# A change to a kernel

A Trainium2 kernel in raw Bass. Each change is traced through the code before it is run; then its result is given, and at the end why.

## The inputs

From the reference program:

~~~python
D_MODEL = 2048
BATCH = 1
SEQ = 256
DEPTH = 2
N_MIXERS = 2
HGRN_EXPAND = 128
HGRN_HEADS = D_MODEL // HGRN_EXPAND
HGRN_F_DIM = HGRN_HEADS * HGRN_EXPAND
HGRN_I_DIM = D_MODEL
HGRN_HEAD_I = HGRN_I_DIM // HGRN_HEADS
CHUNK = 64
CONV_WIDTH = 3
D_FF = 5632
EPS = 1e-6
N_HGRN = (DEPTH + 1) // 2
N_SC = DEPTH // 2
kernel_name = "hgrn2_shortconv_interleaved_trunk"
_drawn_inputs = setup_inputs
def setup_inputs(seed: int = 0) -> dict:
    key = jax.random.key(seed)
    ks = jax.random.split(key, 16)
    f32 = jnp.float32
    def w(k, shape, fan_in):
        return jax.random.normal(k, shape, f32) * (fan_in ** -0.5)
    def gain(k, shape):
        return 1.0 + 0.02 * jax.random.normal(k, shape, f32)
    return {
        "x": jax.random.normal(ks[0], (BATCH, SEQ, D_MODEL), f32),
        "norm_mix": gain(ks[1], (DEPTH, D_MODEL)),
        "norm_ffn": gain(ks[2], (DEPTH, D_MODEL)),
        "hgrn_w_in": w(ks[3], (N_HGRN, D_MODEL, 2 * HGRN_F_DIM + 2 * HGRN_I_DIM), D_MODEL),
        "hgrn_lb_table": 0.1 * jax.random.normal(ks[4], (DEPTH + 1, HGRN_F_DIM), f32),
        "hgrn_out_norm": gain(ks[5], (N_HGRN, HGRN_I_DIM)),
        "hgrn_w_out": w(ks[6], (N_HGRN, HGRN_I_DIM, D_MODEL), HGRN_I_DIM),
        "sc_w_in": w(ks[7], (N_SC, D_MODEL, 3 * D_MODEL), D_MODEL),
        "sc_conv": w(ks[8], (N_SC, CONV_WIDTH, D_MODEL), CONV_WIDTH),
        "sc_w_out": w(ks[9], (N_SC, D_MODEL, D_MODEL), D_MODEL),
        "ffn_w_up": w(ks[10], (DEPTH, D_MODEL, 2 * D_FF), D_MODEL),
        "ffn_conv": w(ks[11], (DEPTH, CONV_WIDTH, 2 * D_FF), CONV_WIDTH),
        "ffn_w_down": w(ks[12], (DEPTH, D_FF, D_MODEL), D_FF),
        "final_norm": gain(ks[13], (D_MODEL,)),
    }
def setup_inputs(seed=0):
    import zlib
    import numpy as np
    out = dict(_drawn_inputs(seed))
    spreads = {}
    factors = {'hgrn_lb_table': 7.612, 'hgrn_out_norm': 3.49, 'final_norm': 7.726, 'norm_ffn': 5.137}
    for name, (base, spread) in spreads.items():
        noise = np.random.default_rng([zlib.crc32(name.encode()), seed]).standard_normal(out[name].shape)
        drawn = base * np.exp(spread * noise) if base else spread * noise
        out[name] = __import__('jax').numpy.asarray(drawn.astype(out[name].dtype))
    for name, factor in factors.items():
        out[name] = (out[name] * factor).astype(out[name].dtype)
    return out
~~~

## The kernel

This version passes the check below. Parts that the changes do not touch are left out, as marked.

~~~python
from contextlib import ExitStack
import concourse.bass as bass
from concourse import mybir
F32 = mybir.dt.float32
F32R = mybir.dt.float32r
U8 = mybir.dt.uint8
ALU = mybir.AluOpType
ACT = mybir.ActivationFunctionType
P = 128
D = 2048
T = 256
FF = 5632
TAPS = 3
EPS = 1e-6
DT = D // P
FT = FF // P
HEADS = 16
TG = 4
GC = TG * P
KC = 2
KW = 4
TW = 2
GW = TW * P
RING = 4
STAGES = 2
SETS = 2
# ... lines 27 to 30 left out
NORM_MIX, NORM_FFN, LB, OUT_NORM = 0, 2 * DT, 4 * DT, 7 * DT
SC_CONV = 8 * DT
FFN_CONV = SC_CONV + TAPS * DT
FFN_ROWS = 2 * TAPS * 2 * FT
PARS = FFN_CONV + FFN_ROWS
class Phase:
    def __init__(self, before, n, groups, k_tiles, scales=0, corrects=True, parts=2):
        self.n, self.groups, self.cpg, self.parts = n, groups, k_tiles // KC, parts
        self.cpi, self.api = groups * self.cpg, groups * parts
# ... lines 40 to 44 left out
        assert self.cpi % RING == 0 and self.c0 % RING == 0 and self.api % SETS == 0
    def steps(self, first, g):
        if self.parts == 1:
            order = [(0, k) for k in range(self.cpg)]
        elif first and g == 0 and self is HGRN_OUT:
            order = [(0, 0), (0, 1), (1, 0), (1, 1), (0, 2), (1, 2), (0, 3), (1, 3)]
        elif first and g == 0 and self.cpg == 8:
            order = [(0, 0), (0, 1), (1, 0), (0, 2), (1, 1), (0, 3), (1, 2), (1, 3)]
        else:
            order = [(part, k) for part in range(2) for k in range(self.cpg // 2)]
        last = self.cpg // self.parts - 1
        return [(part, k, k == 0, k == last) for part, k in order]
    def runs(self, first, g, end):
        single = self.parts == 1 or self is HGRN_IN and first and g == 0
        paired = 0 if single else self.cpg - RUN if self is HGRN_OUT and first and g == 0 else end
        return [range(k, k + RUN) for k in range(0, paired, RUN)] + [range(k, k + 1) for k in range(paired, end)]
HGRN_IN = Phase(None, 4, 4, DT, scales=3)
HGRN_OUT = Phase(HGRN_IN, 2, 2, DT)
UP0 = Phase(HGRN_OUT, 11, 2, DT, scales=2)
DOWN0 = Phase(UP0, 2, 2, FT, corrects=False, parts=1)
SC_IN = Phase(DOWN0, 2, 6, DT, scales=6)
SC_OUT = Phase(SC_IN, 2, 2, DT, corrects=False)
UP1 = Phase(SC_OUT, 11, 2, DT, scales=2)
DOWN1 = Phase(UP1, 2, 2, FT, corrects=False, parts=1)
CHUNKS = DOWN1.c0 + DOWN1.n * DOWN1.cpi
# ... lines 70 to 77 left out
WARM = 16
S_HGRN = S_RS_HGRN + 1
LEVEL, OUTPUT = range(2)
PLAN = [(2, LEVEL, -1), (3, LEVEL, 0), (5, LEVEL, 1), (6, LEVEL, 2), (8, LEVEL, 3), (10, LEVEL, 4),
        (12, LEVEL, 5), (13, LEVEL, 6), (15, LEVEL, 7), (17, OUTPUT, 0)]
V_GROUP = 2
LEAD = 2
HGRN_STAGES = len(PLAN)
RS_AT = 6
LATE_RS_AT = 8
S_RS_OUT = S_HGRN + HGRN_STAGES * HGRN_IN.n
S_RS_UP0 = S_RS_OUT + 1
# ... lines 90 to 96 stand in the diff
    if end > 2:
        with e.Fori(1, end) as i:
            body(i, False)
    elif end == 2:
        body(1, False)
    if peel_last:
        body(phase.n - 1, False)
def trunk(nc, x, parameters, hgrn_w_in, hgrn_w_out, sc_w_in, sc_w_out, ffn_w_up, ffn_w_down, final_norm, identity,
          level_masks, out):
    with ExitStack() as ctx:
        def sb(name, shape, dt=F32):
            return ctx.enter_context(nc.sbuf_tensor(name, shape, dt))
        def sem(name):
            return ctx.enter_context(nc.semaphore(name))
        with nc.sbuf_tensor("act", [P, FT, 2, T], F32R) as act:
            pass
        act_low = sb("act_low", [P, DT, 2, T], F32R)
        scratch_at = ExitStack()
        def scratch(name, shape, dt=F32):
            return scratch_at.enter_context(nc.sbuf_tensor(name, shape, dt))
# ... lines 117 to 125 left out
        x_mirror = scratch("x_mirror", [P, DT, 2, P], F32R)
        sq_mirror = scratch("sq_mirror", [P, 2, P])
        scratch_at.close()
        act_high = sb("act_high", [P, FT - DT, 2, T], F32R)
        h = sb("h", [P, DT, T])
        h_tok = scratch("h_tok", [P, T // P, D])
        final_w = scratch("final_w", [P, D])
        scratch_at.close()
        xn = sb("xn", [P, DT, 2, T], F32R)
# ... lines 135 to 138 left out
        ta = sb("ta", [P, TG, T])
        tb = sb("tb", [P, TG, T])
        sq_acc = sb("sq_acc", [P, 2, T])
        std = sb("std", [P, T + 2])
        rs = sb("rs", [P, T + 2])
        sq_tok = sb("sq_tok", [P, DT // TG, T // P])
# ... lines 145 to 153 left out
        acc = ctx.enter_context(nc.psum_tensor("acc", [P, SETS, TW, 2 * T], F32))
        side = ctx.enter_context(nc.psum_tensor("side", [P, STAGES, TG * T], F32))
# ... lines 156 to 160 left out
        x_loaded = [sem(f"x_loaded{n}") for n in range(DT // TG)]
        par_loaded = sem("par_loaded")
        conv_par_loaded = sem("conv_par_loaded")
        ident_loaded, masks_loaded = sem("ident_loaded"), sem("masks_loaded")
# ... lines 165 to 171 left out
        stage_done = sem("stage_done")
        stage_free = sem("stage_free")
# ... lines 174 to 180 left out
        h_ready = sem("h_ready")
        sq_ready = sem("sq_ready")
        sq_sum = sem("sq_sum")
        input_hi_ready = sem("input_hi_ready")
        xhi_ready = sem("xhi_ready")
        xn_ready = sem("xn_ready")
        mirror_ready = sem("mirror_ready")
        act_ready = sem("act_ready")
        var_ready = sem("var_ready")
        std_ready = sem("std_ready")
        gate_sig = sem("gate_sig")
        conv_ready = sem("conv_ready")
        silu_ready = sem("silu_ready")
# ... lines 194 to 199 stand in the diff
        y_ready = sem("y_ready")
        y_scale = sem("y_scale")
        y_tok_ready = sem("y_tok_ready")
        y_last_ready = sem("y_last_ready")
# ... lines 204 to 209 stand in the diff
            return tokens[..., ::-1]
        def at(i, per, first):
            return i * per + first
        def rows_of(phase, w, k, part, col):
            if phase.parts == 1:
                return w[k * KC * P:(k + 1) * KC * P, bass.ds(col, GC)].rearrange("(k p) n -> p k n", p=P)
            return w[k * KW * P:(k + 1) * KW * P, bass.ds(col + part * GW, GW)].rearrange("(k p) n -> p k n", p=P)
        def raw_slot(phase, c):
            if phase.parts == 1:
                return raw[:, c % RING].rearrange("p a n -> p (a n)").rearrange("p (k n) -> p k n", k=KC)
# ... lines 220 to 225 stand in the diff
                        for kk, (part, k, _, _) in enumerate(phase.steps(first, g)):
                            c = phase.c0 + g * phase.cpg + kk
                            if first and phase is HGRN_IN and g == 0 and kk in X_LOADED_BEFORE:
                                load_x(X_LOADED_BEFORE[kk])
                            if first and phase is HGRN_IN and (g, kk) == (0, LATE_PARAMETERS_BEFORE):
# ... lines 231 to 236 stand in the diff
                            sp.dma_start(raw_slot(phase, c), rows_of(phase, w, k, part, column(i, g))) \
                                .then_inc(w_loaded[c % RING], 16)
                loop(sp, phase, body)
            def load_x(g):
                sp.dma_start(h[:, g * TG:(g + 1) * TG, :], x[:, g * TG:(g + 1) * TG, :]).then_inc(x_loaded[g], 16)
            def load_late_parameters():
                sp.dma_start(par[:, SC_CONV:], parameters[:, SC_CONV:]).then_inc(conv_par_loaded, 16)
                sp.dma_start(masks[:], level_masks).then_inc(masks_loaded, 16)
                sp.dma_start(ident[:], identity).then_inc(ident_loaded, 16)
            def load_first(rows):
                sp.dma_start(raw[:, 0, 0:KW // 2], rows[:, 0:KW // 2]).then_inc(first_rows_loaded, 16)
                sp.dma_start(raw[:, 0, KW // 2:], rows[:, KW // 2:]).then_inc(w_loaded[0], 16)
            sp.dma_start(h[:, 0:TW, :], x[:, 0:TW, :]).then_inc(first_x_loaded, 16)
            stream(HGRN_IN, hgrn_w_in[0], lambda i, g: i * GC + [D, 0, 2 * D, 3 * D][g])
            stream(HGRN_OUT, hgrn_w_out[0], lambda i, g: i * (2 * GC) + g * GC)
            stream(UP0, ffn_w_up[0], lambda i, g: i * GC + g * FF)
            stream(DOWN0, ffn_w_down[0], lambda i, g: i * (2 * GC) + g * GC)
            stream(SC_IN, sc_w_in[0], lambda i, g: i * (2 * GC) + (g // 3) * GC + [D, 2 * D, 0][g % 3])
            stream(SC_OUT, sc_w_out[0], lambda i, g: i * (2 * GC) + g * GC)
            stream(UP1, ffn_w_up[1], lambda i, g: i * GC + g * FF)
            stream(DOWN1, ffn_w_down[1], lambda i, g: i * (2 * GC) + g * GC)
            y = out[0].rearrange("(b p) n -> p b n", p=P)
            for b in range(T // P):
                sp.wait_ge(y_tok_ready, b + 1)
                sp.dma_start(y[:, b, 2 * GC:3 * GC], y_tok[:, b, 2 * GC:3 * GC]).then_inc(y_stored, 16)
                sp.wait_ge(y_last_ready, b + 1)
                sp.dma_start(y[:, b, 3 * GC:], y_tok[:, b, 3 * GC:]).then_inc(y_stored, 16)
            sp.wait_ge(y_stored, 16 * 4 * (T // P))
        @block.gpsimd
        def _(pool):
            for t in (ones, sq_acc, pad):
                nc.gpsimd.memset(t[:], 1.0 if t is ones else 0.0).then_inc(inits, 1)
            nc.gpsimd.memset(a_diag[:], 0.0).then_inc(inits, 1)
        @block.scalar
        def _(act_e):
# ... lines 272 to 277 left out
            def correction(i, phase, g, part, c):
                done = hi_used if phase is HGRN_IN and g == V_GROUP else lo_used
                act_e.wait_ge(done, at(i, phase.cpi, c + 1 + RING))
                a = g * phase.parts + part
                act_e.wait_ge(acc_free, at(i, phase.api, phase.a0 + a + SETS))
                if phase is HGRN_IN and g == V_GROUP:
                    for b in range(T // P):
                        o = nc.scalar.activation(corr[:, b, :], acc[:, a % SETS, b, T:], ACT.Copy,
                                                 scale=rs[:, T + b:T + b + 1])
                else:
                    o = nc.scalar.activation(corr[:], acc[:, a % SETS, :, T:], ACT.Copy)
                o.then_inc(corr_ready, 1)
            def phase_of(phase, pieces, peel_last=False):
                def body(i, first):
                    for g in range(phase.groups):
                        for kk, (part, _, _, ends) in enumerate(phase.steps(first, g)):
                            c = phase.c0 + g * phase.cpg + kk
                            last = isinstance(i, int) and i * phase.cpi + c + RING >= CHUNKS
                            if not last:
                                split(i, phase, c + RING)
                            if ends and phase.corrections:
                                correction(i, phase, g, part, c)
                            pieces(i, first, g, kk)
                loop(act_e, phase, body, peel_last)
# ... lines 302 to 313 left out
            def residual(i, r, part, tile, weight):
                act_e.wait_ge(h_ready, at(i, 4, r + part + 1))
                high_parts(tile + part * TW, weight, TW).then_inc(xhi_ready, 1)
                nc.scalar.activation(ta[:, part * TW:(part + 1) * TW, :], h[:, bass.ds(tile + part * TW, TW), :],
                                     ACT.Square).then_inc(sq_ready, 1)
            def residual_phase(phase, r0, weight, rs_n=None, carry=None):
                def pieces(i, first, g, kk):
                    if carry and first:
                        carry(g, kk)
                    if rs_n is not None and first and (g, kk) == (0, RS_AT):
# ... lines 324 to 326 left out
                    if rs_n is not None and kk == phase.cpg - 1:
                        for part in range(phase.parts):
                            residual(i, r0 + g * phase.parts, part, tile, weight)
                    elif rs_n is None and ends:
                        residual(i, r0 + g * phase.parts, part, tile, weight)
                phase_of(phase, pieces)
            def up_phase(phase, n, rs_n):
                def pieces(i, first, g, kk):
                    if first and (g, kk) == (0, RS_AT):
                        root(rs_n)
                    if (g, kk) == (1, 2):
                        act_e.wait_ge(conv_ready, at(i, 1, n + 1))
                        nc.scalar.activation(ta[:], ta[:], ACT.Silu).then_inc(silu_ready, 1)
                phase_of(phase, pieces)
# ... lines 341 to 359 left out
            def output_steps(i, g, kk):
                if (g, kk) == (0, 0):
                    act_e.wait_ge(scaled_ready, at(i, HGRN_IN.scales, 3))
                    nc.scalar.activation(tb[:], ta[:], ACT.Sigmoid).then_inc(gate_sig, 1)
                if (g, kk) == (0, 3):
                    s = S_HGRN + HGRN_STAGES - 1
                    act_e.wait_ge(act_ready, at(i, 1, 1))
                    nc.scalar.activation(qh[:], side[:, s % STAGES].rearrange("p (j t) -> p j t", j=TG), ACT.Square) \
                        .then_inc(sq_ready, 1)
            def hgrn(i, first, g, kk):
                if first and (g, kk) == (0, X_LATE_AT):
                    input_high_parts(X_LATE)
                if first and g == 0 and kk in SQUARES_AT:
                    n = SQUARES_AT.index(kk)
                    if n >= 2:
                        act_e.wait_ge(sq_sum, n - 1)
                    nc.scalar.activation([ta, tb][n % 2][:], h[:, n * TG:(n + 1) * TG, :], ACT.Square) \
                        .then_inc(sq_ready, 1)
                if first and (g, kk) == (0, HGRN_IN.cpg - 1):
# ... lines 379 to 384 left out
                if (g, kk) in ((1, 0), (2, 0)):
                    act_e.wait_ge(scaled_ready, at(i, HGRN_IN.scales, g))
                    nc.scalar.activation(tb[:], ta[:], ACT.Sigmoid).then_inc(gate_sig, 1)
                if not first:
                    output_steps(i - 1, g, kk)
            phase_of(HGRN_IN, hgrn)
            residual_phase(HGRN_OUT, 0, NORM_FFN, rs_n=1, carry=lambda g, kk: output_steps(HGRN_IN.n - 1, g, kk))
            up_phase(UP0, 0, 2)
            def turned_residual(n):
                for part in range(TG // TW):
                    residual(0, 8 + n * (TG // TW), part, n * TG, NORM_MIX + DT)
            def down(i, first, g, kk):
# ... lines 397 to 399 left out
                if kk != DOWN0.cpg - 1:
                    return
                act_e.wait_ge(lo_used, DOWN0.c0 + (n + 1) * DOWN0.cpg + RING)
                if n:
                    act_e.wait_ge(stage_done, S_DOWN + n)
                for b in range(T // P):
                    o = nc.scalar.activation(sums[:, b], acc[:, (DOWN0.a0 + n) % SETS, b, :], ACT.Copy)
                o.then_inc(acc_free, 1)
            phase_of(DOWN0, down)
            def sc(i, first, g, kk):
                if first and (g, kk) == (0, 0):
                    turned_residual(DT // TG - 1)
                if first and (g, kk) == (0, RS_AT):
                    root(3)
            phase_of(SC_IN, sc)
            residual_phase(SC_OUT, 16, NORM_FFN + DT)
            up_phase(UP1, UP0.n, 4)
            def final(i, first, g, kk):
                if first and (g, kk) == (0, 0):
                    act_e.wait_ge(lo_used, DOWN1.c0 + RING)
                    act_e.dma_start(final_w[:], final_norm.partition_broadcast(P)).then_inc(final_w_loaded, 16)
                    nc.scalar.activation(std[:, 0:1], ones[:, 0:1], ACT.Sqrt)
                if kk == DOWN1.cpg - 1:
                    n = i * DOWN1.groups + g
                    for b in range(T // P):
                        squares(n, b)
                        if n == DT // TG - 1:
                            finish(b)
            def squares(n, b):
                act_e.wait_ge(sum_ready, n * (T // P) + b + 1)
                nc.scalar.activation(ta[:, 2 * b:2 * b + 2, :].rearrange("p j t -> p (j t)"),
                                     h_tok[:, b, n * GC:(n + 1) * GC], ACT.Square,
                                     accum_out=sq_tok[:, n, b:b + 1]).then_inc(sq_tok_ready, 1)
            def finish(b):
                act_e.wait_ge(var_ready, 6 + b)
                nc.scalar.activation(std[:, b:b + 1], std[:, b:b + 1], ACT.Sqrt).then_inc(std_ready, 1)
                act_e.wait_ge(y_ready, 2 * (T // P))
                act_e.wait_ge(y_scale, b + 1)
                for n in range(2):
                    y = y_tok[:, b, n * GC:(n + 1) * GC]
                    nc.scalar.activation(y, y, ACT.Copy, scale=rs[:, b:b + 1]).then_inc(y_scaled, 1)
                for n in range(2):
                    act_e.wait_ge(y_scaled, 2 * b + n + 1)
                    act_e.dma_start(out[0].rearrange("(b p) n -> p b n", p=P)[:, b, n * GC:(n + 1) * GC],
                                    y_tok[:, b, n * GC:(n + 1) * GC]).then_inc(y_stored, 16)
            phase_of(DOWN1, final, peel_last=True)
        @block.vector
        def _(dve):
# ... lines 448 to 458 left out
            def phase_of(phase, pieces, peel_last=False, ahead=None, into=None):
                def body(i, first):
                    links[2] = 0
                    for g in range(phase.groups):
                        for kk, (part, _, _, ends) in enumerate(phase.steps(first, g)):
                            c = phase.c0 + g * phase.cpg + kk
                            last = isinstance(i, int) and i * phase.cpi + c + RING >= CHUNKS
                            if ahead:
                                ahead(i, first, g, kk)
                            early = first and phase is HGRN_IN and g == 0
                            if early and ends:
                                corrected(i, phase, g, part, into(g))
                            if not last:
                                split(i, phase, c + RING)
                            if ends and phase.corrections and not early:
                                corrected(i, phase, g, part, into(g))
                            pieces(i, first, g, kk)
                    if first:
                        links[1] = links[2]
                    assert links[1] == links[2]
                links[1] = 0
                loop(dve, phase, body, peel_last)
                links[0] += phase.n * links[1]
                links[1] = links[2] = 0
# ... lines 483 to 492 left out
            def rms(n, stage, width=T):
                dve.wait_ge(stage_done, stage + 1)
                v.memset(sq_acc[:], 0.0)
                v.tensor_scalar(std[:, 0:width], side[:, stage % STAGES, 0:width], 1.0 / D, EPS, ALU.mult, ALU.add) \
                    .then_inc(var_ready, 1)
                dve.wait_ge(var_ready, n + 1)
                v.sem_inc(stage_free, 1)
                dve.wait_ge(std_ready, n + 1)
                then(v.reciprocal(rs[:, 0:width], std[:, 0:width]))
            def corrected(i, phase, g, part, dst):
                a = g * phase.parts + part
                dve.wait_ge(corr_ready, at(i, phase.corrections, phase.corr0 + a + 1))
                if phase is HGRN_IN and g == V_GROUP:
                    for b in range(T // P):
                        o = v.scalar_tensor_tensor(
                            out=vt[:, part * TW:(part + 1) * TW, b, :],
                            in0=acc[:, a % SETS, b, 0:T].rearrange("p (c d) -> p c d", d=P), scalar=rs[:, T + b:T + b + 1],
                            in1=corr[:, b, :].rearrange("p (c d) -> p c d", d=P), op0=ALU.mult, op1=ALU.add)
                else:
                    o = v.tensor_tensor(dst[:, part * TW:(part + 1) * TW, :], acc[:, a % SETS, :, 0:T],
                                        corr[:], ALU.add)
                o.then_inc(acc_free, 1)
            def await_corrected(i, phase, g):
                dve.wait_ge(acc_free, at(i, phase.api, phase.a0 + (g + 1) * phase.parts + SETS))
            def scaled(i, phase, g, n, dst):
                await_corrected(i, phase, g)
                v.tensor_tensor(dst, dst, rs[:, None, 0:T].to_broadcast([P, TG, T]), ALU.mult) \
# ... lines 520 to 522 left out
            def add_squares(i, per, n, sums, src):
                dve.wait_ge(sq_ready, at(i, per, n + 1))
                dve.wait_ge(sq_sum, at(i, per, sums))
                v.tensor_tensor(sq_acc[:], sq_acc[:], src, ALU.add).then_inc(sq_sum, 1)
            def low_parts(tile, weight, n=TG):
                for j in range(n):
                    o = v.scalar_tensor_tensor(out=xn[:, bass.ds(tile + j, 1), 1, :], in0=h[:, bass.ds(tile + j, 1), :],
                                               scalar=par[:, bass.ds(weight + tile + j, 1)],
                                               in1=xn[:, bass.ds(tile + j, 1), 0, :].bitcast(F32),
                                               op0=ALU.mult, op1=ALU.subtract)
                o.then_inc(xn_ready, 1)
            def split_act(i, tile, src):
                dst = act[:, bass.ds(tile, TG), :, :]
                link(v.tensor_copy(dst[:, :, 0, :], src), i)
                v.tensor_tensor(dst[:, :, 1, :], src, dst[:, :, 0, :].bitcast(F32), ALU.subtract).then_inc(act_ready, 1)
            late = [0, 0]
            carried = []
            def convolve(link, dst, column, step, tiles=range(TG)):
                for tap in reversed(range(TAPS)):
                    for j in tiles:
                        w = par[:, bass.ds(column + tap * step + j, 1)]
                        src = pad[:, j, tap:tap + T]
# ... lines 545 to 556 left out
            def residual_phase(phase, r0, sq0, weight, rs_n=None, rs_stage=None, ahead=None):
                carry = carried.pop() if carried else None
                def pieces(i, first, g, kk):
# ... lines 560 to 566 left out
                    if rs_n is not None and kk == phase.cpg - 1:
                        await_corrected(i, phase, g)
                        link(v.tensor_tensor(tb[:], tb[:], rs[:, None, 0:T].to_broadcast([P, TG, T]), ALU.mult), i)
                        for part in range(phase.parts):
                            dst = h[:, bass.ds(tile + part * TW, TW), :]
                            v.tensor_tensor(dst, dst, tb[:, part * TW:(part + 1) * TW, :], ALU.add).then_inc(h_ready, 1)
                        for part in range(phase.parts):
                            dve.wait_ge(h_ready, at(i, 4, r + part + 1))
                            normed(i, phase, r, sq, part, tile, weight)
                    elif rs_n is None and ends:
# ... lines 577 to 581 left out
                        v.tensor_tensor(dst, dst, acc[:, a % SETS, :, T:], ALU.add).then_inc(h_ready, 1)
                        dve.wait_ge(h_ready, at(i, 4, r + part + 1))
                        v.sem_inc(acc_free, 1)
                        normed(i, phase, r, sq, part, tile, weight)
                phase_of(phase, pieces, ahead=ahead, into=lambda g: tb)
            def up_phase(phase, n, rs_n, rs_stage, conv):
                late_links = 7
                late_base = late[0]
                def late_steps(i, g, kk):
# ... lines 591 to 607 left out
                    else:
                        dst = act[:, bass.ds(i * TG, TG), :, :]
                        v.tensor_tensor(dst[:, :, 1, :], tb[:], dst[:, :, 0, :].bitcast(F32), ALU.subtract) \
                            .then_inc(act_ready, 1)
                        assert late[1] == late_links
                def pieces(i, first, g, kk):
# ... lines 614 to 622 left out
                    if (g, kk) == (1, 1):
                        convolve(lambda ins: link(ins, i), ta, conv + i * TG, 2 * FT, (2, 3)).then_inc(conv_ready, 1)
# ... lines 625 to 640 left out
            v.sem_inc(lo_ready, RING)
            v.sem_inc(acc_free, SETS)
            v.sem_inc(stage_free, STAGES)
# ... lines 644 to 661 left out
            def level_operands(i, m):
# ... lines 663 to 668 left out
                if n == P:
                    v.tensor_tensor(kl[:, buf], kh[:, :, 0:P], suf[:, :, 0:P], ALU.mult).then_inc(qk_ready, 1)
# ... lines 671 to 692 left out
            def take_stage(i, stage):
                s = S_HGRN + stage
                _, _, m = PLAN[stage]
                src = side[:, s % STAGES]
# ... lines 697 to 710 left out
                o.then_inc(stage_free, 1)
# ... lines 712 to 716 left out
            def output_steps(i, g, kk):
                if g:
                    return
                if kk == 0:
                    late[1] = 0
                    dve.wait_ge(stage_done, at(i, HGRN_STAGES, S_HGRN + HGRN_STAGES - 1))
                    v.sem_inc(stage_seen, 1)
# ... lines 724 to 727 left out
                if kk == 2:
                    s = S_HGRN + HGRN_STAGES - 1
                    o_t = side[:, s % STAGES].rearrange("p (j t) -> p j t", j=TG)
                    dve.wait_ge(stage_done, at(i, HGRN_STAGES, s + 1))
# ... lines 732 to 738 left out
                    v.tensor_tensor(dst[:, :, 1, :], tb[:], dst[:, :, 0, :].bitcast(F32), ALU.subtract) \
                        .then_inc(act_ready, 1)
            def output_sums(i, g, kk):
# ... lines 742 to 744 left out
                v.sem_inc(stage_free, 1)
                late_link(i, v.tensor_tensor(sq_acc[:], sq_acc[:], qh[:, 0:2, :], ALU.add))
                v.tensor_tensor(sq_acc[:], sq_acc[:], qh[:, 2:4, :], ALU.add).then_inc(sq_sum, 1)
                assert late[1] == late_links
            def last_take(i, g, kk):
                for stage, (after, what, _) in enumerate(PLAN):
                    if what == LEVEL and g * HGRN_IN.cpg + kk - 2 * HGRN_IN.cpg == after + 2:
                        dve.wait_ge(stage_free, at(i, HGRN_STAGES, S_HGRN + stage + 1 + STAGES))
            def hgrn(i, first, g, kk):
# ... lines 754 to 756 left out
                if first and g == 0 and kk in SQUARES_AT:
                    n_sq = SQUARES_AT.index(kk)
                    dve.wait_ge(sq_ready, n_sq + 1)
                    src = [ta, tb][n_sq % 2]
                    then(v.tensor_tensor(sq_acc[:], sq_acc[:], src[:, 0:2, :], ALU.add))
                    then(v.tensor_tensor(sq_acc[:], sq_acc[:], src[:, 2:4, :], ALU.add))
                    if n_sq == DT // TG - 1:
                        then(v.tensor_copy(sq_mirror[:], mirrored(sq_acc[:, :, P:])))
                    v.sem_inc(sq_sum, 1)
                if first and (g, kk) == (0, last):
                    rms(0, S_RS_HGRN, T + 2)
                if kk == last and g != V_GROUP:
                    scaled(i, HGRN_IN, g, min(g, V_GROUP), ta[:])
# ... lines 770 to 773 left out
                if (g, kk) == (1, 0):
                    dve.wait_ge(gate_sig, at(i, 3, 1))
                    for j in range(TG):
                        c = bass.ds(i * TG + j, 1)
                        o = v.tensor_scalar(fpre[:, j, :], tb[:, j, :], one_less_lb[:, c], lb[:, c], ALU.mult, ALU.add)
                    link(o, i)
                    v.tensor_scalar(kh[:], fpre[:], -1.0, 1.0, ALU.mult, ALU.add)
                    v.tensor_scalar(kl[:, 1], mirrored(fpre[:, :, P:]), -1.0, 1.0, ALU.mult, ALU.add)
                if not first:
                    output_sums(i - 1, g, kk)
                if n == 0:
                    dve.wait_ge(gate_sig, at(i, 3, 2))
                    v.scalar_tensor_tensor(out=qh[:], in0=ta[:], scalar=float(P) ** -0.5, in1=tb[:],
                                           op0=ALU.mult, op1=ALU.mult).then_inc(qk_ready, 1)
                    dve.wait_ge(qk_ready, at(i, 1 + len(LEVELS), 1))
            def levels(i, first, g, kk):
# ... lines 790 to 792 left out
                n = g * HGRN_IN.cpg + kk - 2 * HGRN_IN.cpg
                done = [stage for stage, (after, what, _) in enumerate(PLAN) if what == LEVEL and n == after + 1]
                for stage in done:
                    dve.wait_ge(stage_done, at(i, HGRN_STAGES, S_HGRN + stage + 1))
                    v.sem_inc(stage_seen, 1)
# ... lines 798 to 803 left out
                for stage in done:
                    take_stage(i, stage)
            phase_of(HGRN_IN, hgrn, ahead=levels, into=lambda g: ta)
# ... lines 807 to 812 left out
            up_phase(UP0, 0, 2, S_RS_UP0, FFN_CONV)
            finish_up0 = carried.pop()
            def turned_residual(n):
                s, r = S_DOWN + n, 8 + n * (TG // TW)
                dve.wait_ge(stage_done, s + 1)
                for part in range(TG // TW):
                    dst = h[:, n * TG + part * TW:n * TG + (part + 1) * TW, :]
                    v.tensor_tensor(dst, dst, side[:, s % STAGES, part * TW * T:(part + 1) * TW * T]
                                    .rearrange("p (j t) -> p j t", t=T), ALU.add).then_inc(h_ready, 1)
                dve.wait_ge(h_ready, r + TG // TW)
                v.sem_inc(stage_free, 1)
                for part in range(TG // TW):
                    normed(0, DOWN0, r, r + 8, part, n * TG, NORM_MIX + DT)
# ... lines 826 to 831 left out
            phase_of(DOWN0, down)
            def sc(i, first, g, kk):
                if first and (g, kk) == (0, 0):
                    turned_residual(DT // TG - 1)
# ... lines 836 to 838 left out
                if g % 3 == 2 and kk == 0:
                    link(convolve(lambda ins: link(ins, i), tb, SC_CONV + tile, DT), i)
                if kk != last:
                    return
                if g % 3 == 0:
                    scaled(i, SC_IN, g, g, ta[:])
                elif g % 3 == 1:
# ... lines 846 to 848 left out
                    link(v.tensor_tensor(u, u, ta[:], ALU.mult), i)
                else:
                    scaled(i, SC_IN, g, g, ta[:])
                    await_scaled(i, SC_IN, g)
                    link(v.tensor_tensor(tb[:], ta[:], tb[:], ALU.mult), i)
                    split_act(i, tile, tb[:])
            phase_of(SC_IN, sc, into=lambda g: pad[:, :, TAPS - 1:] if g % 3 == 1 else ta)
            residual_phase(SC_OUT, 16, 24, NORM_FFN + DT)
            up_phase(UP1, UP0.n, 4, S_RS_UP1, FFN_CONV + TAPS * 2 * FT)
            carry = carried.pop()
            def final(i, first, g, kk):
                n = i * DOWN1.groups + g
# ... lines 861 to 874 stand in the diff
                    then(v.tensor_tensor(sq_part[:], sq_part[:], sq_tok[:, 2], ALU.add))
                    then(v.tensor_scalar(sq_part[:], sq_part[:], 1.0 / D, EPS, ALU.mult, ALU.add))
                if kk != DOWN1.cpg - 1:
                    return
                if n == DT // TG - 1:
                    for b in range(T // P):
# ... lines 881 to 886 stand in the diff
                    dve.wait_ge(final_w_loaded, 16)
                for b in range(T // P):
# ... lines 889 to 898 stand in the diff
                    dve.wait_ge(first_block_done, 1)
                else:
                    dve.wait_ge(hi_used, CHUNKS + RING)
                add_down(g, b, cols)
                dve.wait_ge(sq_tok_ready, n * (T // P) + b + 1)
                v.scalar_tensor_tensor(out=std[:, b:b + 1], in0=sq_tok[:, n, b:b + 1], scalar=1.0 / D,
                                       in1=sq_part[:, b:b + 1], op0=ALU.mult, op1=ALU.add).then_inc(var_ready, 1)
                dve.wait_ge(std_ready, 6 + b)
                v.reciprocal(rs[:, b:b + 1], std[:, b:b + 1]).then_inc(y_scale, 1)
                dve.wait_ge(y_scale, b + 1)
# ... lines 909 to 916 stand in the diff
            mm = nc.tensor.matmul
            def stage(s, steps, i=0, per=0):
                pe.wait_ge(stage_free, at(i, per, s + 1))
                for step in steps:
                    o = step(side[:, s % STAGES])
                o.then_inc(stage_done, 1)
            def turn(src, column, n=P):
                return lambda to: nc.tensor.transpose(to[:, column:column + n], src, ident[0:n, 0:n])
            def token_sums(column):
                blocks = (sq_acc[:, :, 0:P], sq_mirror[:])
                return [lambda to, b=b, j=j: mm(to[:, column + b:column + b + 1], blocks[b][:, j],
                                                ones[:, 0:1], start=(j == 0), stop=(j == 1))
                        for b in range(T // P) for j in range(2)]
            def sum_squares(n, s, tokens_too=False):
                pe.wait_ge(sq_sum, SQUARES_BY[n])
                stage(s, [lambda to, j=j: mm(to[:, 0:T], ones[:], sq_acc[:, j, :], start=(j == 0), stop=(j == 1))
                          for j in range(2)] + (token_sums(T) if tokens_too else []))
            def feature_highs(to, c, src, k, begin, second_half=None):
                w = w_parts[:, c % RING]
                for q in range(KW):
                    if second_half and q == KW // 2:
                        second_half()
                    for j in range(TW):
                        o = mm(to[:, j, :], w[:, q, 0, j * P:(j + 1) * P],
                               src[:, k * KW + q, :, :].rearrange("p n t -> p (n t)"), start=begin and q == 0,
                               stop=False, skip_group_check=True)
                o.then_inc(hi_used, 1)
            def feature_lows(to, c, src, k, end):
                w = w_parts[:, c % RING]
                for q in range(KW):
                    for j in range(TW):
                        o = mm(to[:, j, T:], w[:, q, 1, j * P:(j + 1) * P], src[:, k * KW + q, 0, :], start=False,
                               stop=end and q == KW - 1, skip_group_check=True)
                o.then_inc(lo_used, 1)
            def x_block(src, t, n, b):
                return x_mirror[:, t, n] if b else src[:, t, n, 0:P]
            def token_boths(to, c, src, k, begin):
                w = w_parts[:, c % RING]
                for q in range(KW):
                    for b in range(T // P):
                        o = mm(to[:, b, :], x_block(src, k * KW + q, 0, b), w[:, q].rearrange("p n d -> p (n d)"),
                               start=begin and q == 0, stop=False, skip_group_check=True)
                o.then_inc(lo_used, 1)
            def token_highs(to, c, src, k, end):
                w = w_parts[:, c % RING]
                for q in range(KW):
                    for b in range(T // P):
                        o = mm(to[:, b, T:], x_block(src, k * KW + q, 1, b), w[:, q, 0, :], start=False,
                               stop=end and q == KW - 1, skip_group_check=True)
                o.then_inc(hi_used, 1)
            def wide_tokens(to, c, src, k, begin, end, blocks=range(T // P)):
                w = w_parts[:, c % RING]
                for q in range(KC):
                    t = k * KC + q
                    hi, lo = (w[:, 2 * q:2 * q + 2, n, :] for n in range(2))
                    for b in blocks:
                        x_hi, x_lo = (src[:, t, n, b * P:(b + 1) * P] for n in range(2))
                        bank = to[:, b, :]
                        mm(bank, x_hi, hi, start=begin and q == 0, stop=False)
# ... lines 976 to 978 left out
            def last_chunks(to, c0, src, steps):
                for b in range(T // P):
                    for n, (_, k, begin, end) in enumerate(steps):
# ... lines 982 to 984 left out
                        low, high = wide_tokens(to, c0 + n, src, k, begin, end, [b])
# ... lines 986 to 993 left out
            def phase_of(phase, src, ready, ready0, per=1, rs=None, pieces=None, carry=None, rs_at=(0, RS_AT)):
                def between(i, first, g, kk):
                    if carry and first:
                        carry(g, kk)
                    if first and rs and (g, kk) == rs_at:
                        sum_squares(*rs)
                    if pieces:
                        pieces(i, first, g, kk)
                def body(i, first):
                    for g in range(phase.groups):
                        seen = 0
                        steps = phase.steps(first, g)
                        ends_here = phase is DOWN1 and i == DOWN1.n - 1 and g == DOWN1.groups - 1
                        for run in phase.runs(first, g, phase.cpg - RING * ends_here):
                            chunks = []
                            for kk in run:
                                part, k, begin, end = steps[kk]
                                c = phase.c0 + g * phase.cpg + kk
                                a = g * phase.parts + part
                                if begin:
# ... lines 1014 to 1025 left out
                                to = acc[:, a % SETS]
                                if phase.parts == 1:
                                    pe.wait_ge(lo_ready, at(i, phase.cpi, c + 1 + RING))
                                    low, high = wide_tokens(to, c, src, k, begin, end)
                                    low.then_inc(lo_used, 1)
                                    high.then_inc(hi_used, 1)
                                elif phase is HGRN_IN and g == V_GROUP:
# ... lines 1033 to 1035 left out
                                    token_boths(to, c, src, k, begin)
                                else:
                                    feature_highs(to, c, src, k, begin, await_second_half if halves else None)
# ... lines 1039 to 1044 left out
                            for c, to, k, end in chunks:
                                if phase is HGRN_IN and g == V_GROUP:
                                    token_highs(to, c, src, k, end)
                                else:
                                    pe.wait_ge(lo_ready, at(i, phase.cpi, c + 1 + RING))
                                    feature_lows(to, c, src, k, end)
                            between(i, first, g, run[-1])
                        if ends_here:
                            last_chunks(acc[:, g % SETS], CHUNKS - RING, src, steps[-RING:])
                loop(pe, phase, body)
            pe.sem_inc(hi_used, RING)
            pe.sem_inc(lo_used, RING)
            pe.wait_ge(inits, 1)
            for _ in range(WARM):
                mm(side[:, 0, 0:P], ones[:], ones[:], start=True, stop=True)
            def output(i, g, kk):
                if (g, kk) != (0, 1):
                    return
                pe.wait_ge(acc_free, at(i, HGRN_IN.api, (V_GROUP + 1) * HGRN_IN.parts + SETS))
                pe.wait_ge(stage_free, at(i, HGRN_STAGES, S_HGRN + HGRN_STAGES - 1 + STAGES))
                steps = []
                for j in range(TG):
                    for b, a, col, begin, end in ((0, a_diag[:, j, 0], 0, j % 2 == 0, True),
                                                  (0, a_off[:, j], P, False, False),
                                                  (1, a_diag[:, j, 1], P, False, True)):
                        steps.append(lambda to, j=j, b=b, a=a, col=col, begin=begin, end=end: mm(
                            to[:, j * T + col:j * T + col + P], vt[:, j, b], a, start=begin, stop=end,
                            skip_group_check=True))
                stage(S_HGRN + HGRN_STAGES - 1, steps, i, HGRN_STAGES)
            def hgrn(i, first, g, kk):
                if not first:
                    output(i - 1, g, kk)
                n = g * HGRN_IN.cpg + kk - 2 * HGRN_IN.cpg
                for s, (after, what, m) in enumerate(PLAN):
# ... lines 1079 to 1090 left out
                    stage(S_HGRN + s, steps, i, HGRN_STAGES)
            G = DT // TG
            phase_of(HGRN_IN, xn, xn_ready, 0, 2, (0, S_RS_HGRN, True), hgrn, rs_at=divmod(LATE_RS_AT, HGRN_IN.cpg))
            phase_of(HGRN_OUT, act, act_ready, 0, 1, (1, S_RS_OUT), carry=lambda g, kk: output(HGRN_IN.n - 1, g, kk))
            phase_of(UP0, xn, xn_ready, 2 * G, 2, (2, S_RS_UP0))
            def turn_sums(n):
                pe.wait_ge(acc_free, DOWN0.a0 + n + 1 + SETS)
                pe.wait_ge(ident_loaded, 16)
                stage(S_DOWN + n, [turn(sums[:, b, j * P:(j + 1) * P], j * T + b * P)
                                   for j in range(TG) for b in range(T // P)])
            def turn_down(i, first, g, kk):
                n = i * DOWN0.groups + g
                if kk == 0 and n:
                    turn_sums(n - 1)
            def turn_last(g, kk):
                if (g, kk) == (0, 0):
                    turn_sums(DT // TG - 1)
            phase_of(DOWN0, act, act_ready, G, pieces=turn_down)
# ... lines 1109 to 1122 stand in the diff
    import numpy as np
    import concourse.bacc as bacc
    from concourse.bass_utils import run_bass_kernel_spmd
    nc = bacc.Bacc("TRN2", target_bir_lowering=False, num_devices=1)
    x = np.asarray(inputs["x"]).reshape(T, DT, P)
    rows = [np.asarray(inputs[name]).reshape(-1, P) for name in _PARAMETERS]
    arrays = {"in_x": np.ascontiguousarray(x.transpose(2, 1, 0)),
              "in_parameters": np.ascontiguousarray(np.concatenate(rows, axis=0).T)}
    arrays.update({f"in_{name}": np.ascontiguousarray(inputs[name]) for name in _WEIGHTS})
    s, t = np.arange(P)[:, None], np.arange(P)[None, :]
    pairs = [((s // (2 * n) == t // (2 * n)) & (s // n % 2 == 0))[:, np.arange(P) // n % 2 == 1] for n in LEVELS[:-1]]
    arrays["in_identity"] = np.eye(P, dtype=np.float32)
    arrays["in_level_masks"] = np.concatenate([m[::turn] for m in [s == t] + pairs for turn in (1, -1)],
# ... lines 1136 to 1140 left out
~~~

## The check

Each version is built for the chip and then run in the instruction-level simulator with its race detector on. The run must end, and the outputs must be finite and agree with the reference within bounds. A version can fail by a data race, a semaphore race, a deadlock, NaN or inf, wrong values, a read of memory that it has not written, or a refusal by the build. The simulator fills memory that was never written with NaN and refuses most reads of bytes that still belong to an earlier tile. The race detector takes semaphore waits and drains, with what follows from them, as order. Queue order serves between TensorE's matmuls and transposes, except in the row-tile case below; on another engine it does not order a compute instruction's write after an earlier compute instruction's read, whatever the distance. It also counts as data races, when nothing orders them, two engines on one PSUM bank and 32-partition quadrant, reads included; two matmuls from different row tiles of one tiling mode into one bank and quadrant; and two Pool instructions in which different Q7 cores both read or both write the same 16 partitions, the cores being counted from each operand's start partition. A wait on an engine's compute instruction covers its earlier compute instructions. Most reads of SBUF or PSUM bytes last written under another tensor's name are refused, padding included.

## Change 1, to the kernel above

~~~diff
--- before.py
+++ after.py
@@ -90,7 +90,9 @@
 S_DOWN = S_RS_UP0 + 1
 S_RS_SC = S_DOWN + DT // TG
 S_RS_UP1, S_H = S_RS_SC + 1, S_RS_SC + 2
-TURN_H_AT = [6, 9, 12, 15]
+QUARTER = P // 4
+TURN_H_AT = [5, 6, 12, 15]
+MOVE_H_AT = [14, 18, 22, 26]
 def loop(e, phase, body, peel_last=False):
     body(0, True)
     end = phase.n - peel_last
@@ -194,6 +196,7 @@
         qk_ready = sem("qk_ready")
         final_w_loaded = sem("final_w_loaded")
         h_turned = sem("h_turned")
+        h_moved = sem("h_moved")
         sum_ready = sem("sum_ready")
         sq_tok_ready = sem("sq_tok_ready")
         first_block_done = sem("first_block_done")
@@ -204,6 +207,10 @@
         y_scaled = sem("y_scaled")
         y_stored = sem("y_stored")
         sums = tb[:].rearrange("p j t -> p (j t)").rearrange("p (b n) -> p b n", b=T // P)
+        def by_feature(t):
+            return t.rearrange("p (a j f) -> p j a f", a=4, f=QUARTER)
+        def features(t):
+            return t.rearrange("p (j a f) -> p j a f", a=4, f=QUARTER)
         y_tok = h[:].rearrange("p j t -> p (j t)").rearrange("p (b n) -> p b n", b=T // P)
         block = ctx.enter_context(nc.Block())
         def mirrored(tokens):
@@ -220,6 +227,13 @@
             return raw[:, c % RING]
         @block.sync
         def _(sp):
+            def move_h(m, a):
+                src = [ta, tb][m % 2][a * QUARTER:(a + 1) * QUARTER].rearrange("p j t -> p (j t)") \
+                    .rearrange("p (b q n) -> p b q n", q=4, n=P)
+                first = m * GC + a * P
+                for q in range(4):
+                    sp.dma_start(h_tok[q * QUARTER:(q + 1) * QUARTER, :, first:first + P], src[:, :, q, :]) \
+                        .then_inc(h_moved, 16)
             def stream(phase, w, column):
                 def body(i, first):
                     for g in range(phase.groups):
@@ -231,6 +245,13 @@
                                 load_late_parameters()
                             sp.wait_ge(lo_ready, at(i, phase.cpi, c + 1))
                             sp.sem_inc(loads_begun, 1)
+                            if first and phase is DOWN1:
+                                for m, begin in enumerate(MOVE_H_AT):
+                                    a = g * phase.cpg + kk - begin
+                                    if a == 0:
+                                        sp.wait_ge(h_turned, m + 1)
+                                    if 0 <= a < 4:
+                                        move_h(m, a)
                             if first and c == 0:
                                 load_first(rows_of(phase, w, k, part, column(i, g)))
                                 continue
@@ -861,14 +882,12 @@
                 cols = slice(n * GC, (n + 1) * GC)
                 if first:
                     carry(g, kk)
-                if first and g == 0 and kk - 1 in TURN_H_AT:
-                    m = TURN_H_AT.index(kk - 1)
-                    dve.wait_ge(stage_done, S_H + m + 1)
-                    v.tensor_copy(h_tok[:, :, m * GC:(m + 1) * GC],
-                                  side[:, (S_H + m) % STAGES].rearrange("p (b n) -> p b n", b=T // P)) \
-                        .then_inc(h_turned, 1)
-                    dve.wait_ge(h_turned, m + 1)
-                    v.sem_inc(stage_free, 1)
+                if first and g == 0 and kk in TURN_H_AT:
+                    m = TURN_H_AT.index(kk)
+                    if m >= 2:
+                        dve.wait_ge(h_moved, 16 * 16 * (m - 1))
+                    v.transpose([ta, tb][m % 2][:].rearrange("p j t -> p (j t)"),
+                                h[:, m * TG:(m + 1) * TG, :].rearrange("p j (b n) -> p b j n", n=QUARTER)).then_inc(h_turned, 1)
                 if (n, kk) == (DT // TG - 1, RING):
                     dve.wait_ge(sq_tok_ready, n * (T // P))
                     then(v.tensor_tensor(sq_part[:], sq_tok[:, 0], sq_tok[:, 1], ALU.add))
@@ -881,6 +900,8 @@
                         finish(n, g, b, cols)
                     return
                 dve.wait_ge(hi_used, DOWN1.c0 + (n + 1) * DOWN1.cpg + RING)
+                if n == 0:
+                    dve.wait_ge(h_moved, 16 * 16 * (DT // TG))
                 for b in range(T // P):
                     add_down(g, b, cols)
                 if n == 0:
@@ -889,10 +910,12 @@
                     dve.wait_ge(sum_ready, n * (T // P) + b + 1)
                     if b == T // P - 1:
                         v.sem_inc(acc_free, 1)
-                    v.tensor_tensor(y_tok[:, b, cols], h_tok[:, b, cols], final_w[:, cols], ALU.mult) \
+                    v.tensor_tensor(features(y_tok[:, b, cols]), by_feature(h_tok[:, b, cols]), features(final_w[:, cols]),
+                                    ALU.mult) \
                         .then_inc(y_ready, 1)
             def add_down(g, b, cols):
-                v.tensor_tensor(h_tok[:, b, cols], h_tok[:, b, cols], acc[:, g % SETS, b, :], ALU.add) \
+                v.tensor_tensor(by_feature(h_tok[:, b, cols]), by_feature(h_tok[:, b, cols]), features(acc[:, g % SETS, b, :]),
+                                ALU.add) \
                     .then_inc(sum_ready, 1)
             def finish(n, g, b, cols):
                 if b == 0:
@@ -909,8 +932,8 @@
                 dve.wait_ge(y_ready, n * (T // P))
                 y = y_tok[:, b, 2 * GC:3 * GC]
                 v.tensor_scalar(y, y, rs[:, b:b + 1], None, ALU.mult).then_inc(y_tok_ready, 1)
-                v.scalar_tensor_tensor(out=y_tok[:, b, cols], in0=h_tok[:, b, cols], scalar=rs[:, b:b + 1],
-                                       in1=final_w[:, cols], op0=ALU.mult, op1=ALU.mult).then_inc(y_last_ready, 1)
+                v.scalar_tensor_tensor(out=features(y_tok[:, b, cols]), in0=by_feature(h_tok[:, b, cols]),
+                                       scalar=rs[:, b:b + 1], in1=features(final_w[:, cols]), op0=ALU.mult, op1=ALU.mult).then_inc(y_last_ready, 1)
             phase_of(DOWN1, final, True)
         @block.tensor
         def _(pe):
@@ -1109,14 +1132,7 @@
             phase_of(SC_IN, xn, xn_ready, 4 * G, 2, (3, S_RS_SC), carry=turn_last)
             phase_of(SC_OUT, act, act_ready, G + UP0.n)
             phase_of(UP1, xn, xn_ready, 6 * G, 2, (4, S_RS_UP1))
-            def turn_h(g, kk):
-                if g == 0 and kk in TURN_H_AT:
-                    n = TURN_H_AT.index(kk)
-                    pe.wait_ge(ident_loaded, 16)
-                    pe.wait_ge(h_ready, 6 * G)
-                    stage(S_H + n, [turn(h[:, n * TG + j, b * P:(b + 1) * P], (b * TG + j) * P)
-                                    for b in range(T // P) for j in range(TG)])
-            phase_of(DOWN1, act, act_ready, 2 * G + UP0.n, carry=turn_h)
+            phase_of(DOWN1, act, act_ready, 2 * G + UP0.n)
 _WEIGHTS = ["hgrn_w_in", "hgrn_w_out", "sc_w_in", "sc_w_out", "ffn_w_up", "ffn_w_down", "final_norm"]
 _PARAMETERS = ["norm_mix", "norm_ffn", "hgrn_lb_table", "hgrn_out_norm", "sc_conv", "ffn_conv"]
 def kernel(**inputs):
~~~

### Trace

1. The diff, hunk by hunk.
 - Constants: `QUARTER` = 32, `TURN_H_AT` becomes [5, 6, 12, 15], and `MOVE_H_AT` = [14, 18, 22, 26] is new.
 - One new semaphore, `h_moved`.
 - Views `by_feature` and `features` over 512 columns.
 - Sync: `move_h`, 4 DMAs per (m, a), from `ta`/`tb` to `h_tok`, each adding 16 to `h_moved`.
 - Sync stream: in DOWN1's first body the moves go between `wait_ge(lo_ready, ...)` and the weight load.
 - Vector `final`: the PSUM copies become `v.transpose` from `h` into `ta`/`tb`, with a wait on `h_moved` for m >= 2.
 - Vector: a wait for `h_moved` 1024 before the first `add_down`.
 - `add_down`, the `y_tok` products and `finish` use permuted views.
 - Tensor: `turn_h` and its `stage(S_H + n, ...)` are removed.

2. Layout. The transpose input for m is `h[:, m*4:m*4+4, :]` viewed as b(8), j(4), n(32). In 32x32 blocks, partition a*32+r of the output, column (b8*4+j)*32+f, gets h[a*32+f, 4m+j, b8*32+r]. `move_h` splits 1024 columns as (b=2, q=4, n=128), so b8 = 4b+q and n = j*32+f. The destination is partition q*32+r, block b, column m*512 + a*128 + j*32 + f. The token is b*128+q*32+r, which matches. `by_feature` reads (a j f) as j, a, f, and `features` reads the natural j*128+a*32+f in the same order. The values come out in the right places, including in `finish`.

3. Operands. Each view has three free dims: 4, 4, 32 for the arithmetic and 8, 4, 32 for the transpose input, all stepping inside a partition. `add_down` has one PSUM input and one SBUF input, as the Trainium skill's PSUM page allows. The transpose goes SBUF to SBUF on full partitions in multiples of 32, which is the form that skill gives for VectorE. It does not state whether the builder accepts the one-dim output view beside the three-dim input. DMA partitions come from dim 0 on both sides. No fault is seen here.

4. Does `h_tok` have a writer for all of it, and is the write ordered after the old readers of those bytes? Over m, a and q the DMAs cover 4 x 4 x 128 = 2048 columns, all 128 partitions and both blocks. `h_tok` (16 KiB) and `final_w` (8 KiB) lie where `xn` (32 KiB) is. UP1's matmuls read `xn` last. Sync's first move waits for `h_turned` 1, given at Vector kk = 5, deep into DOWN1, when Vector has split chunk 9; the split's own waits are left out. Tensor matmuls finish in program order, so any use count from a DOWN1 chunk covers UP1. Nothing visible breaks this.

5. Prior users of `ta`/`tb`. UP1's carry runs in early DOWN1 pieces, and its steps are in left-out lines, so the first transposes at kk = 5 and 6 cannot be fully checked against it. Scalar's `squares` writes `ta` only after `sum_ready`, which follows the wait for `h_moved` 1024. That later reuse is closed.

6. Could the new waits deadlock? Sync at kk waits `lo_ready` c0+kk+1, so with the initial RING it needs chunk kk-4 split. Vector splits chunk kk+4 before `pieces`.
 - m = 0 moves at sync kk 14 to 17. Vector's wait at kk = 12 comes after splitting chunk 16, and kk = 17 needs only chunk 13.
 - m = 1 moves at 18 to 21. Vector's wait for 512 at kk = 15 has split chunk 19, and kk = 21 needs 17.
 - m = 2 moves at 22 to 25, m = 3 at 26 to 29 (g = 1, kk 4 to 7, since cpg = 22). Vector's wait for 1024 at kk = 21 has split chunk 25, and sync at 29 needs exactly 25. The moves precede that load, so it closes.
 - `h_turned` 3 and 4 come at Vector kk 12 and 15, which need loads only up to chunks 16 and 19, before sync 22 and 26. There is no cycle.

7. Counts. Each m has 4 x 4 = 16 DMAs of 16, or 256. The wait for m = 2 is `16 * 16 * (m - 1)` = 256, for m = 3 it is 512, and the last is 1024. The totals match the code's intention.

8. Can a wait of 256 be met by anything other than m = 0's sixteen DMAs? Sync has no wait on `h_moved` anywhere. At Vector's kk = 12, chunk 16 is split, so `lo_ready` can be c0+21 and sync may reach kk = 20. `h_turned` 2 came at Vector kk = 6, so the condition `sp.wait_ge(h_turned, m + 1)` at sync kk = 18 is already true. Sync can therefore issue m = 1's moves for a = 0, 1, 2, twelve DMAs worth 192, while m = 0's last moves are still in flight. Both sets increment the one `h_moved`.

9. Does issue order close that? The Trainium skill's DMA page says that completion is not FIFO per issuing engine, and that two DMAs in flight sharing a semaphore can pass an intermediate wait before the earlier one has landed. A 32-partition copy uses 16 engines, each posting +1 on its own. So 256 can be made of, say, 240 from m = 0 and 16 from m = 1. Vector would then transpose m = 2 into `ta` while the a = 3 DMA of m = 0 still reads `ta`. No other wait covers that DMA.

10. The same for m = 3: at Vector kk = 15 chunk 19 is split, sync can reach kk = 23, and m = 2's a = 0 and 1 are issuable because `h_turned` reached 3 at kk = 12. The wait for 512 can be met by m = 2's increments in place of m = 1's. The last wait, 1024, is the full total and is sound. The unchanged code keeps adjacent loads apart: `w_loaded` has one semaphore per slot, and `conv_par_loaded`, `masks_loaded` and `ident_loaded` are separate; `y_stored` is awaited only at its total.

11. The removed parts. `stage(S_H + n)`, its `stage_done` wait and the `stage_free` increment go together, and S_H is the last stage number, so the visible counts remain paired. The removed `h_ready` wait belonged to Tensor; Vector itself waited on `h_ready` in SC_OUT. `y_tok` overwrites `h` after `h_moved` 1024, which follows all four `h_turned`, so that write after read is ordered.

12. Weighing: layout, deadlock and coverage hold. The fault is the intermediate waits of 256 and 512 on `h_moved`, reachable by increments of a later group. The unordered overwrite of `ta`/`tb` is its consequence; the wait with mixed increments is met first, so the forecast is a semaphore race.

Verdict before the run: it fails with a semaphore race (chance of passing: 13 in 100).

### Result

The version was refused by the build.

~~~text
AssertionError: scalar_tensor_tensor: in0 lowers to [[4096, 128], [32, 4], [128, 4], [1, 32]], which has 3 free dimensions of more than one element; the compiler back end takes at most two besides the partition dimension (contiguous dimensions merge: slice or rearrange the operand so that they do, or issue one scalar_tensor_tensor per outer index) (the compiler back end: "ScalarTensorTensor instruction requires 2D or 3D inputs")
  line 105, in loop: body(phase.n - 1, False)
  line 496, in body: pieces(i, first, g, kk)
  line 900, in final: finish(n, g, b, cols)
  line 935, in finish: v.scalar_tensor_tensor(out=features(y_tok[:, b, cols]), in0=by_feature(h_tok[:, b, cols]),
~~~

## Trying a fix

The build refuses the `scalar_tensor_tensor` that the change rewrote in `finish`. `by_feature` reads 512 columns as j, a, f with steps 128, 32 and 1 over (a j f), so `in0` has counts 4, 4, 32. The message prints steps 32, 128 and 1: j steps by 32 and a by 128. None merge, and at most two free dimensions are taken. A repair needs one instruction for each j, leaving `in0` as [128, 4], [1, 32], with `y_last_ready` raised once, by the last. The `tensor_tensor` calls with such views were built before it and stay. The refusal also hides the fault of steps 8 to 10: the waits for 256 and 512 on the one `h_moved` can count a later group's DMAs. One semaphore for each of `ta` and `tb` cures that, since a buffer's next moves follow its wait through `h_turned`.

~~~diff
--- before.py
+++ after.py
@@ -197,5 +197,5 @@
         final_w_loaded = sem("final_w_loaded")
         h_turned = sem("h_turned")
-        h_moved = sem("h_moved")
+        h_moved = [sem(f"h_moved{n}") for n in range(2)]
         sum_ready = sem("sum_ready")
         sq_tok_ready = sem("sq_tok_ready")
@@ -234,5 +234,5 @@
                 for q in range(4):
                     sp.dma_start(h_tok[q * QUARTER:(q + 1) * QUARTER, :, first:first + P], src[:, :, q, :]) \
-                        .then_inc(h_moved, 16)
+                        .then_inc(h_moved[m % 2], 16)
             def stream(phase, w, column):
                 def body(i, first):
@@ -886,5 +886,5 @@
                     m = TURN_H_AT.index(kk)
                     if m >= 2:
-                        dve.wait_ge(h_moved, 16 * 16 * (m - 1))
+                        dve.wait_ge(h_moved[m % 2], 16 * 16 * (m // 2))
                     v.transpose([ta, tb][m % 2][:].rearrange("p j t -> p (j t)"),
                                 h[:, m * TG:(m + 1) * TG, :].rearrange("p j (b n) -> p b j n", n=QUARTER)).then_inc(h_turned, 1)
@@ -902,5 +902,6 @@
                 dve.wait_ge(hi_used, DOWN1.c0 + (n + 1) * DOWN1.cpg + RING)
                 if n == 0:
-                    dve.wait_ge(h_moved, 16 * 16 * (DT // TG))
+                    for moved in h_moved:
+                        dve.wait_ge(moved, 16 * 16 * (DT // TG // 2))
                 for b in range(T // P):
                     add_down(g, b, cols)
@@ -933,6 +934,9 @@
                 y = y_tok[:, b, 2 * GC:3 * GC]
                 v.tensor_scalar(y, y, rs[:, b:b + 1], None, ALU.mult).then_inc(y_tok_ready, 1)
-                v.scalar_tensor_tensor(out=features(y_tok[:, b, cols]), in0=by_feature(h_tok[:, b, cols]),
-                                       scalar=rs[:, b:b + 1], in1=features(final_w[:, cols]), op0=ALU.mult, op1=ALU.mult).then_inc(y_last_ready, 1)
+                for j in range(TG):
+                    o = v.scalar_tensor_tensor(out=features(y_tok[:, b, cols])[:, j], in0=by_feature(h_tok[:, b, cols])[:, j],
+                                               scalar=rs[:, b:b + 1], in1=features(final_w[:, cols])[:, j],
+                                               op0=ALU.mult, op1=ALU.mult)
+                o.then_inc(y_last_ready, 1)
             phase_of(DOWN1, final, True)
         @block.tensor
~~~

Each product now has two free dimensions in `in0`, and its last piece covers the other three. Each `h_moved` semaphore gets 256 per group: m = 2 and m = 3 wait for 256, the first sums for 512 on both. Moves of m + 2 need `h_turned`, raised after that wait, so the counts cannot mix. The open risk is step 5: the carry's last reads of `ta` and `tb` before the transposes. One more semaphore is used. Chance of passing: 70 in 100.

The patched version failed with a data race.

~~~text
RaceCondition: Single-core race (core 0)
WRITE(tb) without proper synchronization with prior op READ(tb) which is DVE instruction #2031, but this WRITE is only synchronized with DVE instructions through #2029.
Prior Instruction I-6966 : DVE TensorTensor out=[dt.float32r@act_set+20736:[[22528, 128], [512, 4], [1, 256]]] in=[dt.float32@tb_set:[[1024, 128], [1, 1024]], dt.float32@act_set+20480:[[22528, 128], [512, 4], [1, 256]]] op=AluOpType.subtract  update:S[act_ready]++1
Current Instruction I-6974 : DVE StreamTranspose out=[dt.float32@tb_set:[[1024, 128], [1, 1024]]] in=[dt.float32@h_set+1024:[[4096, 128], [32, 8], [256, 4], [1, 32]]]  update:S[h_turned]++1
~~~

### A second try, on top of the first

The build's refusal is gone; a race that it hid now shows, the one step 5 could not check. I-6966 is the last subtraction of UP1's carry: its output offset 20736 is 40 × 512 + 256, so the tile is 40, the last group. It reads `tb` and raises `act_ready`. I-6974 is the transpose of m = 1 at kk = 6, since its input starts at 1024 in `h`; it overwrites `tb`. Its order reaches DVE #2029 only, and the read is #2031. Queue order does not order this write after that read. Moving these copies from `h_tok` to `ta` and `tb` set it off. The repair is a wait for that increment: 4 from HGRN_IN, 11 from UP0, 4 from SC_IN and 11 from UP1 make 30. It belongs to m = 1 alone; m = 3 comes later on Vector.

~~~diff
--- before.py
+++ after.py
@@ -887,4 +887,6 @@
                     if m >= 2:
                         dve.wait_ge(h_moved[m % 2], 16 * 16 * (m // 2))
+                    if m == 1:
+                        dve.wait_ge(act_ready, 2 * (DT // TG) + UP0.n + UP1.n)
                     v.transpose([ta, tb][m % 2][:].rearrange("p j t -> p (j t)"),
                                 h[:, m * TG:(m + 1) * TG, :].rearrange("p j (b n) -> p b j n", n=QUARTER)).then_inc(h_turned, 1)
~~~

The wait for 30 counts every increment of `act_ready`, so the subtraction's read of `tb` is done before the transpose writes. It cannot deadlock: the subtraction stands earlier in Vector's queue, and Tensor's waits already count 19 before UP1's eleven. The first transpose, into `ta`, was not reported. What follows has not been run as far as is known: the moves into `h_tok`, the `h_moved` waits and the permuted sums, where another fault could show. Chance of passing: 80 in 100.

The patched version passed the check.

The run confirms that one product for each j builds and that the wait for 30 orders `tb`; the patched version was not run on a chip. The patch cures both faults at the cost of three more instructions per block. Not proven is the `h_moved` split, since no run had the single semaphore. What orders the first transpose, into `ta`, after the carry's use of it lies in left-out lines; only the runs of the two patched versions speak for it. "A repair needs one instruction for each j" is too strong: the message also allows "slice or rearrange the operand so that they do".

## Why change 1 failed

The rule comes from the message: `scalar_tensor_tensor` takes at most two free dimensions besides the partition dimension, counted after contiguous ones merge. Before the change, `in0=h_tok[:, b, cols]` was one contiguous run. `features(...)` still merges into one run of 512, so only `in0` offended.

The second fault has the check's rule: on Vector, queue order does not order a write after an earlier read, however far apart. Before the change, no write of `tb` stood where the transposes now are: Vector copied PSUM into `h_tok` at these places.

On a chip. The build refuses this version, so no program exists and nothing reaches a chip.

The trace in hindsight. Step 3 went wrong. It counted "4, 4, 32 for the arithmetic" as one case, asked what the builder accepts only for the transpose, and closed with "No fault is seen here". It assumed that `scalar_tensor_tensor` takes what `tensor_tensor` takes. It also counted `features` as three dims, though it merges into one. The printed uses of `scalar_tensor_tensor` in the passing code, such as `vt[:, part * TW:(part + 1) * TW, b, :]` and `qh[:]`, have at most two free dims; that was a hint, the limit itself is in the message.

Step 12 ranked a run-time fault first, though a build refusal precedes any run. Steps 8 to 10 recount correctly, but that semaphore race was mended in the first patch, before any run could meet it, so it stays likely and not run. The patched version lacks it: m = 2 cannot move before the wait for m = 0 is over.

Step 5 left `tb` open, and the race was there. The printed late step reads `tb[:]` and signals `act_ready`, so a transpose into `tb` with no printed wait on that signal was reason enough to name the race as a risk in step 12.

To carry over. When a change gives an operand a permuted view, merge its dimensions by hand and count the free ones left for each instruction that takes it. A view that `tensor_tensor` accepts may be refused in `scalar_tensor_tensor`, which takes at most two after merging. When it also reuses a buffer as scratch, find the last reader and the wait that covers it, on the same engine too.
